# A change to a kernel

A Trainium2 kernel in Tile for eight cores. Each change is traced through the code before it is run; then its result is given, and at the end why.

## The inputs

From the reference program:

~~~python
D_MODEL = 1024
BATCH = 1
SEQ = 2048
DEPTH = 1
MEM_LEN = 256
CHUNK = 64
EPS = 1e-6
MLSTM_HEADS = 4
MLSTM_W = D_MODEL // 2
MLSTM_HD = MLSTM_W // MLSTM_HEADS
CONV_W = 4
F_BIAS_LO = 3.0
F_BIAS_HI = 6.0
GLA_HEADS = 4
GLA_WV = D_MODEL // 2
GLA_WK = GLA_WV // 2
GLA_DK = GLA_WK // GLA_HEADS
GLA_DV = GLA_WV // GLA_HEADS
GLA_RANK = 16
GLA_TAU = 16.0
XATTN_HEADS = 4
XATTN_HD = D_MODEL // XATTN_HEADS
D_FF = 4 * D_MODEL
IN_SPLITS = [MLSTM_W, MLSTM_W, MLSTM_W, MLSTM_W, MLSTM_HEADS, MLSTM_HEADS,
             GLA_WK, GLA_WK, GLA_WV, GLA_WV, GLA_RANK]
D_IN = sum(IN_SPLITS)
IN_SPLIT_IDX = [int(c) for c in np.cumsum(IN_SPLITS)[:-1]]
MIX_W = MLSTM_W + GLA_WV
kernel_name = 'hybrid_mlstm_gla_block'
_drawn_inputs = setup_float32
def setup_float32(seed: int = 0) -> dict:
    key = jax.random.key(0)
    ks = jax.random.split(key, 24)
    f32 = jnp.float32
    def nrm(k, shape, scale):
        return jax.random.normal(k, shape, f32) * scale
    def gain(k, shape):
        return 1.0 + 0.01 * jax.random.normal(k, shape, f32)
    f_bias = (jnp.linspace(F_BIAS_LO, F_BIAS_HI, MLSTM_HEADS, dtype=f32)[None]
              + nrm(ks[6], (DEPTH, MLSTM_HEADS), 0.01))
    return {
        'x': nrm(ks[0], (BATCH, SEQ, D_MODEL), 1.0),
        'mem': nrm(ks[1], (BATCH, MEM_LEN, D_MODEL), 1.0),
        'mix_norm_g': gain(ks[2], (DEPTH, D_MODEL)),
        'w_in': nrm(ks[3], (DEPTH, D_MODEL, D_IN), D_MODEL ** -0.5),
        'conv_w': nrm(ks[4], (DEPTH, CONV_W, 2 * MLSTM_W), CONV_W ** -0.5),
        'conv_b': nrm(ks[5], (DEPTH, 2 * MLSTM_W), 0.01),
        'mlstm_i_b': nrm(ks[7], (DEPTH, MLSTM_HEADS), 0.1),
        'mlstm_f_b': f_bias,
        'mlstm_norm_g': gain(ks[8], (DEPTH, MLSTM_W)),
        'gla_wa2': nrm(ks[9], (DEPTH, GLA_RANK, GLA_WK), GLA_RANK ** -0.5),
        'gla_ba': nrm(ks[10], (DEPTH, GLA_WK), 0.1),
        'gla_norm_g': gain(ks[11], (DEPTH, GLA_WV)),
        'w_out': nrm(ks[12], (DEPTH, MIX_W, D_MODEL), MIX_W ** -0.5),
        'xattn_norm_g': gain(ks[13], (DEPTH, D_MODEL)),
        'mem_norm_g': gain(ks[14], (DEPTH, D_MODEL)),
        'wq_x': nrm(ks[15], (DEPTH, D_MODEL, D_MODEL), D_MODEL ** -0.5),
        'wk_x': nrm(ks[16], (DEPTH, D_MODEL, D_MODEL), D_MODEL ** -0.5),
        'wv_x': nrm(ks[17], (DEPTH, D_MODEL, D_MODEL), D_MODEL ** -0.5),
        'wo_x': nrm(ks[18], (DEPTH, D_MODEL, D_MODEL), D_MODEL ** -0.5),
        'mlp_norm_g': gain(ks[19], (DEPTH, D_MODEL)),
        'w1': nrm(ks[20], (DEPTH, D_MODEL, D_FF), D_MODEL ** -0.5),
        'w2': nrm(ks[21], (DEPTH, D_FF, D_MODEL), D_FF ** -0.5),
        'final_norm_g': gain(ks[22], (D_MODEL,)),
    }
def setup_float32(seed=0):
    import zlib
    import numpy as np
    out = dict(_drawn_inputs(seed))
    spreads = {}
    factors = {'mix_norm_g': 5.368,
     'conv_b': 64.0,
     'mlstm_i_b': 64.0,
     'mlstm_norm_g': 200.0,
     'gla_ba': 3.067,
     'gla_norm_g': 35.018,
     'xattn_norm_g': 23.447,
     'mem_norm_g': 24.349,
     'mlp_norm_g': 177.225,
     'final_norm_g': 178.351}
    for name, (base, spread) in spreads.items():
        noise = np.random.default_rng([zlib.crc32(name.encode()), seed]).standard_normal(out[name].shape)
        drawn = base * np.exp(spread * noise) if base else spread * noise
        out[name] = __import__('jax').numpy.asarray(drawn.astype(out[name].dtype))
    for name, factor in factors.items():
        out[name] = (out[name] * factor).astype(out[name].dtype)
    return out
def setup_inputs():
    return {k: jnp.asarray(v).astype(jnp.bfloat16) for k, v in setup_float32(0).items()}
~~~

## The kernel

This version passes the check below. Parts that the changes do not touch are left out, as marked.

~~~python
import math
from concourse import mybir
import concourse.bass as bass
A = mybir.AluOpType
AF = mybir.ActivationFunctionType
AX = mybir.AxisListType
BF = mybir.dt.bfloat16
F32 = mybir.dt.float32
H16 = mybir.dt.float16
LN16 = math.log(16.0)
EPS = 1e-6
NEG = -1.0e30
LNC = math.log(0.25 * 128 ** -0.5)
PE = mybir.EngineType.PE
PL = mybir.EngineType.Pool
CORE = ("core_a", "core_b", "hbm")
def input_shard_spec():
    return {
        "wk_x": (None, None, CORE),
        "wv_x": (None, None, CORE),
    }
def kernel(tc, ins, outs):
    nc = tc.nc
    out = outs[0]
    G = [list(range(8))]
    ds = bass.ds
    x = ins["x"][0]
    mem = ins["mem"][0]
    w_in = ins["w_in"][0]
    nc.scalar.preload_act_table_set("natural_log_exp_and_others")
    pid = nc.partition_id()
    with tc.sbuf_pool(name="cst", bufs=1) as cst, \
            tc.sbuf_pool(name="wp", bufs=1) as wp, \
            tc.psum_pool(name="ps", bufs=1) as ps:
        def mm_bank(name):
            return ps.tile([128, 512], F32, name=name, tag="mm", bufs=4)
        def tp_bank(name):
            return ps.tile([128, 8, 128], H16, name=name, tag="tp", bufs=2)
        def sm_bank(name):
            return ps.tile([128, 512], F32, name=name, tag="sm", bufs=2)
        mx_cm = tc.sbuf_pool(name="mix", bufs=1)
        mx_ = mx_cm.__enter__()
        wk = mx_
        DV, AC = mybir.EngineType.DVE, mybir.EngineType.Activation
        ms0 = tc.manual_schedule(engines={PE, PL, DV, AC})
        ms0.__enter__()
        xt = cst.tile([128, 2, 1024], BF, name="xt")
        for t in range(2):
            nc.sync.dma_start(out=xt[:, t, :], in_=x[ds(pid * 256 + t * 128, 128), :])
        xh = mx_.tile([3, 1024], BF, name="xh", tag="wks")
        nc.sync.dma_start(out=xh[:], in_=x[ds((pid * 256 + 2045) % 2048, 3), :])
        ptab = cst.tile([128, 16], F32, name="ptab")
        nc.vector.memset(ptab[:, 0:8], 1.0)
        nc.vector.memset(ptab[:, 8:16], 0.0)
        half = cst.tile([128, 16], F32, name="half")
        nc.vector.memset(half[:], -0.5)
        epsc = cst.tile([128, 1], F32, name="epsc")
        nc.vector.memset(epsc[:], EPS)
        mask01 = mx_.tile([128, 384], H16, name="mask01")
        nc.vector.memset(mask01[:], 1.0)
        ident = cst.tile([128, 128], BF, name="ident")
        nc.gpsimd.memset(ident[:], 1.0)
        nc.gpsimd.affine_select(out=ident[:], in_=ident[:], pattern=[[-1, 128]], compare_op=A.is_equal, fill=0.0,
                                base=0, channel_multiplier=1)
        identh = cst.tile([128, 128], H16, name="identh")
        nc.vector.tensor_copy(identh[:], ident[:])
        identf = cst.tile([128, 128], F32, name="identf")
        nc.vector.tensor_copy(identf[:], ident[:])
        vec = cst.tile([50, 128], BF, name="vec")
        vec2 = cst.tile([32, 128], BF, name="vec2")
        voff = {}
        rows = [0, 0]
        def vload(which, key, ap, n):
            row = rows[which]
            nc.gpsimd.dma_start(out=(vec, vec2)[which][row:row + n, :], in_=ap)
            voff[key] = row + 50 * which
            rows[which] += n
        vload(0, "mixg", ins["mix_norm_g"].rearrange("o (k p) -> (o k) p", p=128), 8)
        vload(0, "ba", ins["gla_ba"].rearrange("o (k p) -> (o k) p", p=128), 2)
        vload(0, "cw", ins["conv_w"][0].rearrange("j (k p) -> (j k) p", p=128), 32)
        vload(0, "cb", ins["conv_b"].rearrange("o (k p) -> (o k) p", p=128), 8)
        W_ga = mx_.tile([128, 8, 16], BF, name="w_ga")
        nc.gpsimd.dma_start(out=W_ga[:], in_=w_in[:, 3592:3608].rearrange("(k p) c -> p k c", p=128))
        ifb = mx_.tile([4, 2], BF, name="ifb")
        nc.gpsimd.dma_start(out=ifb[:, 0:1], in_=ins["mlstm_i_b"].rearrange("o h -> h o"))
        nc.gpsimd.dma_start(out=ifb[:, 1:2], in_=ins["mlstm_f_b"].rearrange("o h -> h o"))
        wa2 = mx_.tile([16, 256], BF, name="wa2")
        nc.gpsimd.dma_start(out=wa2[:], in_=ins["gla_wa2"][0])
        for o in (0, 256):
            nc.gpsimd.affine_select(out=mask01[:, o:o + 128], in_=mask01[:, o:o + 128], pattern=[[1, 128]],
                                    compare_op=A.is_ge, fill=0.0, base=0, channel_multiplier=-1)
        vload(1, "memg", ins["mem_norm_g"].rearrange("o (k p) -> (o k) p", p=128), 8)
        vload(1, "mng", ins["mlstm_norm_g"].rearrange("o (k p) -> (o k) p", p=128), 4)
        vload(1, "gng", ins["gla_norm_g"].rearrange("o (k p) -> (o k) p", p=128), 4)
        vload(1, "xg", ins["xattn_norm_g"].rearrange("o (k p) -> (o k) p", p=128), 8)
        vload(1, "mlpg", ins["mlp_norm_g"].rearrange("o (k p) -> (o k) p", p=128), 8)
        LV = cst.tile([128, 8, 2, 256], H16, name="LV", tag="x1")
        nc.gpsimd.memset(LV[:, 0:6], 0.0)
        RING = 9
        def chunk(name, pieces, shape=None):
            t = wp.tile([128, 8, 512], BF, name=name, tag="ring", bufs=RING)
            v = t if shape is None else t[:].rearrange("p a b -> p (a b)")[:, 0:shape[0] * shape[1]].rearrange(
                "p (a b) -> p a b", a=shape[0])
            for (dst, src) in pieces:
                nc.sync.dma_start(out=v[:, dst[0]:dst[1], :], in_=src)
            return v
        def colchunk(name, w, c0, n, parts=4):
            step = 8 // parts
            return chunk(name, [((i * step, (i + 1) * step),
                                 w[i * step * 128:(i + 1) * step * 128, c0:c0 + n].rearrange("(k p) c -> p k c", p=128))
                                for i in range(parts)], shape=(8, n))
        W_b = colchunk("w_gq_if", w_in, 2048, 264)
        W_mv = colchunk("w_mv", w_in, 1024, 512)
        W_mk = colchunk("w_mk", w_in, 512, 512)
        W_gv = colchunk("w_gv", w_in, 2568, 512)
        W_gk = colchunk("w_gk", w_in, 2312, 256)
        W_mq = colchunk("w_mq", w_in, 0, 512)
        W_mo = colchunk("w_mo", w_in, 1536, 512)
        W_gr = colchunk("w_gr", w_in, 3080, 512)
        memkv = wp.tile([128, 8, 512], BF, name="memkv", tag="ring", bufs=RING)
        memkvf = memkv[:].rearrange("p a b -> p (a b)")
        memt = memkvf[:, 0:2048].rearrange("p (t d) -> p t d", t=2)
        wkv = memkvf[:, 2048:4096].rearrange("p (w k c) -> p w k c", w=2, k=8)
        nc.sync.dma_start(out=memt, in_=mem.rearrange("(t p) d -> p t d", p=128))
        nc.sync.dma_start(out=wkv[:, 0], in_=ins["wk_x"][0].rearrange("(k p) c -> p k c", p=128))
        nc.sync.dma_start(out=wkv[:, 1], in_=ins["wv_x"][0].rearrange("(k p) c -> p k c", p=128))
        fg = cst.tile([128, 1024], BF, name="fg")
        wu = mm_bank("wu")
        for i in range(40):
            nc.tensor.matmul(wu[:, 0:128], lhsT=ident[:], rhs=ident[:], start=True, stop=True)
        pm = cst.tile([128, 8], F32, name="pm")
        nc.vector.tensor_copy(pm[:], ptab[:, ds(8 - pid, 8)])
        ones4 = mx_.tile([4, 128], F32, name="ones4")
        nc.vector.memset(ones4[:], 1.0)
        onesg = mx_.tile([128, 256], F32, name="onesg")
        nc.vector.memset(onesg[:], 1.0)
        gW = mx_.tile([128, 8, 80], BF, name="gW")
        nc.vector.memset(gW[:], 0.0)
        Rt = mx_.tile([128, 256], F32, name="Rt")
        nc.vector.memset(Rt[:], 0.0)
        vA = mx_.tile([128, 2, 4, 129], H16, name="vA")
        nc.vector.memset(vA[:, :, :, 128:129], 1.0)
        Sb = mx_.tile([128, 2, 256], H16, name="Sb")
        nc.vector.memset(Sb[:], 0.0)
        vT = cst.tile([128, 84], F32, name="vT")
        vTb = cst.tile([128, 84], BF, name="vTb")
        def vecT(src, c0, n):
            vps = ps.tile([128, 8, 128], BF, name=f"vps{c0}", tag="tp", bufs=2)
            nc.tensor.transpose(vps[:, 0, 0:n], src[0:n, :], ident[0:n, 0:n])
            nc.vector.tensor_copy(vT[:, c0:c0 + n], vps[:, 0, 0:n])
            nc.vector.tensor_copy(vTb[:, c0:c0 + n], vT[:, c0:c0 + n])
        vecT(vec, 0, 50)
        def vcol(key, i=0):
            return vT[:, voff[key] + i:voff[key] + i + 1]
        def rstd_of(ss, n, scale, name, P=128):
            r = wk.tile([P, n], F32, name=name)
            nc.vector.tensor_scalar(out=r[:], in0=ss, scalar1=scale, scalar2=EPS, op0=A.mult, op1=A.add)
            nc.gpsimd.tensor_tensor(out=r[:], in0=r[:], in1=half[0:P, 0:n], op=A.pow)
            return r
        junk = cst.tile([128, 1024], H16, name="junk")
        def tr_evac(xs, dst, gkey, name, P=128, ks=range(8), nd=5, idt=None, dt=H16):
            tp = ps.tile([128, 8, 128], dt, name=name + "_tp", tag="tp", bufs=2)
            ks = list(ks)
            for k in ks:
                nc.tensor.transpose(tp[:, k, 0:P], xs[:, k * 128:(k + 1) * 128], (identh if idt is None else idt)[0:P, 0:P])
            g0 = voff[gkey]
            k0 = ks[0]
            if nd:
                nc.vector.tensor_tensor(out=dst[:, k0:k0 + nd], in0=tp[:, k0:k0 + nd, 0:P],
                                        in1=vTb[:, g0 + k0:g0 + k0 + nd].unsqueeze(2).to_broadcast([128, nd, P]),
                                        op=A.mult)
            for k in ks[nd:]:
                nc.scalar.activation(dst[:, k], tp[:, k, 0:P], AF.Copy, scale=vT[:, g0 + k:g0 + k + 1])
        def norm_xs(src, name, P=128, sq_dve=False, early=False):
            ss = wk.tile([P, 1], F32, name=name + "_ss")
            xs = wk.tile([P, 1024], H16, name=name + "_xs", tag="xs3" if P == 3 else "xs128", bufs=1 if P == 3 else 2)
            if sq_dve:
                nc.vector.scalar_tensor_tensor(out=xs[:], in0=src, scalar=1.0, in1=src, op0=A.mult, op1=A.mult,
                                               accum_out=ss[:])
            else:
                nc.scalar.activation(junk[0:P, :], src, AF.Square, accum_out=ss[:])
            if early:
                r = wk.tile([P, 1], F32, name=name + "_r")
                nc.scalar.activation(r[:], ss[:], AF.Ln, scale=1.0 / 1024, bias=epsc[0:P, :])
                nc.scalar.activation(r[:], r[:], AF.Exp, scale=-0.5)
            else:
                r = rstd_of(ss[:], 1, 1.0 / 1024, name + "_r", P)
            if P == 3:
                nc.vector.tensor_tensor(out=r[:], in0=r[:], in1=pm[0:3, 0:1], op=A.mult)
            nc.vector.tensor_scalar(out=xs[:], in0=src, scalar1=r[:, 0:1], scalar2=None, op0=A.mult)
            return xs
        hT = mx_.tile([128, 8, 260], H16, name="hT", tag="t4c")
        xss0 = [norm_xs(xt[:, t, :], f"xn{t}", sq_dve=(t == 1), early=True) for t in range(2)]
        xsh = norm_xs(xh[:], "xnh", P=3, early=True)
        for t in range(2):
            tr_evac(xss0[t], hT[:, :, 4 + t * 128:132 + t * 128], "mixg", f"xn{t}")
        tr_evac(xsh, hT[:, :, 1:4], "mixg", "xnh", P=3, nd=8)
        ifbf = mx_.tile([4, 2], F32, name="ifbf")
        nc.vector.tensor_copy(ifbf[:], ifb[:])
        nc.vector.tensor_copy(gW[:, :, 64:80], W_ga[:])
        nc.vector.tensor_copy(gW[:, :, 0:4], W_b[:, :, 0:4])
        nc.vector.tensor_copy(gW[:, :, 32:36], W_b[:, :, 4:8])
        ms0.__exit__(None, None, None)
        EXK = cst.tile([128, 8, 512], H16, name="EXK")
        EXS = mx_.tile([128, 8, 772], H16, name="EXS")
        EXA = mx_.tile([128, 8, 10], F32, name="EXA")
        with tc.collective(replica_groups=G, shared_outs=[EXK[:], EXS[:], EXA[:]], sems=3) as cc:
            semS, semK, semA = cc.sems
            ms = tc.manual_schedule(engines={PE, PL})
            ms.__enter__()
            def conv_proj(W, h, ci, dst, name):
# ... lines 212 to 215 left out
                y = wk.tile([128, 256], F32, name=name + "_y", tag="cy", bufs=2)
# ... lines 217 to 220 left out
                th = wk.tile([128, 256], F32, name=name + "_th", tag="cth", bufs=2)
                ta = nc.scalar.activation(th[:], y[:], AF.Tanh, scale=0.5)
                return ta, nc.vector.scalar_tensor_tensor(out=dst, in0=th[:], scalar=1.0, in1=y[:], op0=A.add, op1=A.mult)
            def pair_proj(W, c0, dst, scale, name):
                u = mm_bank(name + "_u")
                for c in range(2):
                    for k in range(8):
                        nc.tensor.matmul(u[:, c * 256:(c + 1) * 256], lhsT=W[:, k, c0 + c * 128:c0 + (c + 1) * 128],
                                         rhs=hT[:, k, 4:260], start=(k == 0), stop=(k == 7))
                nc.scalar.activation(dst[:].rearrange("p c t -> p (c t)"), u[:], AF.Copy, scale=scale)
            def tok_proj(W, t, name, evac):
                u = mm_bank(name)
                for k in range(8):
                    nc.tensor.matmul(u[:], lhsT=hT[:, k, 4 + t * 128:132 + t * 128], rhs=W[:, k, :], start=(k == 0),
                                     stop=(k == 7))
                evac(u)
            kT = mx_.tile([128, 4, 256], H16, name="kT")
            qT = mx_.tile([128, 4, 256], H16, name="qT")
            gkT = mx_.tile([128, 2, 256], H16, name="gkT")
            gqT = mx_.tile([128, 2, 256], H16, name="gqT")
            gv = mx_.tile([128, 2, 512], H16, name="gv")
            vecT(vec2, 50, 32)
            def mv(t):
                tok_proj(W_mv, t, f"mv{t}", lambda u: nc.scalar.copy(
                    vA[:, t, :, 0:128], u[:].rearrange("p (h e) -> p h e", h=4)))
            def gvp(t):
                tok_proj(W_gv, t, f"gv{t}", lambda u: nc.scalar.copy(gv[:, t, :], u[:]))
            def kproj(h):
                return conv_proj(W_mk, h, 4 + h, kT[:, h, :], f"k{h}")
# ... lines 250 to 252 left out
            gaT = mx_.tile([16, 256], H16, name="gaT")
            nc.scalar.copy(gaT[:], gps[64:80, 0:256])
            irow = mx_.tile([4, 256], F32, name="irow")
            nc.vector.tensor_scalar(out=irow[:], in0=gps[0:4, 0:256], scalar1=ifbf[:, 0:1], scalar2=None, op0=A.add)
            zrow = mx_.tile([4, 256], F32, name="zrow")
# ... lines 258 to 263 left out
            def log_sigmoid(z, shape, name):
                az = wk.tile(shape, F32, name=name + "_a", **({"tag": "garg", "bufs": 2} if shape[0] == 128 else {}))
                nc.scalar.activation(az[:], z, AF.Abs)
                nc.scalar.activation(az[:], az[:], AF.Exp, scale=-1.0)
                nc.scalar.activation(az[:], az[:], AF.Ln, bias=1.0)
                ls = az
                nc.vector.scalar_tensor_tensor(out=ls[:], in0=z, scalar=0.0, in1=az[:], op0=A.min, op1=A.subtract)
                return ls
            lf = log_sigmoid(zrow[:], [4, 256], "lf")
            zg = wk.tile([128, 512], F32, name="zg", tag="garg", bufs=2)
# ... lines 274 to 277 left out
            Frow = mx_.tile([4, 256], F32, name="Frow")
            nc.vector.tensor_tensor_scan(out=Frow[:], data0=onesg[0:4, :], data1=lf[:], initial=0.0, op0=A.mult, op1=A.add)
            nc.vector.tensor_tensor(out=Rt[0:4, :], in0=irow[:], in1=Frow[:], op=A.subtract)
            Arow = mx_.tile([4, 256], F32, name="Arow")
            nc.vector.tensor_tensor_scan(out=Arow[:], data0=Rt[0:4, :], data1=Rt[0:4, :], initial=NEG, op0=A.max,
                                         op1=A.max)
            nAr = mx_.tile([4, 256], F32, name="nAr")
            nc.vector.tensor_scalar(out=nAr[:], in0=Arow[:], scalar1=-1.0, scalar2=None, op0=A.mult)
            NB = mx_.tile([128, 4, 256], F32, name="NB", tag="NB")
            NB2 = mx_.tile([128, 4, 128], F32, name="NB2")
            nAd = nc.dram_tensor("nAd", [1, 4, 256], F32)
# ... lines 289 to 291 left out
            Bc = mx_.tile([128, 2, 256], F32, name="Bc")
# ... lines 293 to 299 left out
            fadiag = mx_.tile([4, 8], F32, name="fadiag")
# ... lines 301 to 306 left out
            mine = mx_.tile([128, 772], H16, name="mine")
            minef = mx_.tile([128, 10], F32, name="minef")
            nc.vector.tensor_copy(minef[:, 0:8], cps[:, 256:264])
            cols = mx_.tile([128, 2, 96], F32, name="cols")
# ... lines 311 to 314 left out
            wcol = mx_.tile([128, 2, 4], F32, name="wcol")
# ... lines 316 to 319 left out
            nc.vector.tensor_copy(minef[:, 8:10], Bc[:, :, 255])
            incA = cc.remote_dma_broadcast_einops(EXA[:], minef[:], remote_sem=semA, repeat="R p f -> S p R f")
            gvp(1)
            kproj(2)
# ... lines 324 to 326 left out
            for half_ in (128, 64, 32):
                n = 128 // half_
                Bv = Bc[:].rearrange("p c (n two s) -> p (c n) two s", two=2, s=half_)
                arg = wk.tile([128, 2 * n, 2, half_], F32, name=f"ga{half_}", tag="garg", bufs=2)
# ... lines 331 to 333 left out
                E = wk.tile([128, 2 * n, 2, half_], H16, name=f"gE{half_}", tag=f"gE{half_}")
# ... lines 335 to 337 left out
            argd = wk.tile([128, 16, 32], F32, name="gad", tag="garg", bufs=2)
# ... lines 339 to 343 left out
            bl16 = mx_.tile([128, 2], F32, name="bl16")
            nc.vector.tensor_scalar(out=bl16[:], in0=minef[:, 8:10], scalar1=1.0 / 16, scalar2=None, op0=A.mult)
            kwT = wk.tile([128, 2, 256], H16, name="kwT")
# ... lines 347 to 349 left out
            kw = wk.tile([128, 2, 2, 128], H16, name="kw", tag="xs3")
# ... lines 351 to 355 left out
            wks = mx_.tile([128, 2, 4, 128], H16, name="wks", tag="wks")
# ... lines 357 to 375 left out
            for hp in range(2):
# ... lines 377 to 384 left out
                else:
                    st_last = nc.vector.tensor_copy(mine[:, hp * 258:(hp + 1) * 258], st[:, 0:258])
            incS = cc.remote_dma_broadcast_einops(EXS[:], mine[:], remote_sem=semS, repeat="R p f -> S p R f")
            for (dst, src) in ((NB2[:], NB[:, :, 128:256]), (NB[:, :, 0:128], NB[:, :, 0:128])):
                nc.gpsimd.affine_select(out=dst, in_=src, pattern=[[0, 4], [1, 128]], compare_op=A.is_ge, fill=NEG,
                                        base=0, channel_multiplier=-1)
            with tc.issue_after(st_act.ins):
                mxs = [norm_xs(memt[:, t, :], f"mn{t}") for t in range(2)]
            cc.wait_inc(semA, incA, acquire=[EXA[:]])
            with tc.issue_after(st_last.ins):
                sc = EXA
                dec = mx_.tile([128, 8, 6], F32, name="dec")
# ... lines 397 to 399 left out
                Gs = mx_.tile([128, 9, 6], F32, name="Gs")
# ... lines 401 to 403 left out
                L = mx_.tile([128, 8, 4], F32, name="L")
                nc.vector.tensor_tensor(out=L[:], in0=sc[:, :, 0:4], in1=sc[:, :, 4:8], op=A.add)
                nc.vector.tensor_tensor(out=L[:], in0=L[:], in1=Gs[:, 1:9, 0:4], op=A.add)
                pneg = mx_.tile([128, 8], F32, name="pneg")
                nc.vector.tensor_scalar(out=pneg[:], in0=pm[:], scalar1=-1.0, scalar2=-NEG, op0=A.add, op1=A.mult)
                nc.vector.tensor_tensor(out=L[:], in0=L[:], in1=pneg[:].unsqueeze(2).to_broadcast([128, 8, 4]), op=A.add)
                m_in = mx_.tile([128, 4], F32, name="m_in")
                nc.vector.reduce_max(out=m_in[:], in_=L[:].rearrange("p j h -> p h j"), axis=AX.X)
                nc.vector.tensor_tensor(out=m_in[:], in0=m_in[:], in1=Gs[:, 0, 0:4], op=A.max)
                wj = mx_.tile([128, 8, 6], F32, name="wj")
# ... lines 414 to 419 left out
            ab = mx_.tile([128, 2, 3, 4], F32, name="ab")
            Ap = mx_.tile([128, 2, 4], F32, name="Ap")
# ... lines 422 to 432 left out
            dg = mx_.tile([128, 7, 6, 128], H16, name="dg")
# ... lines 434 to 444 left out
            with tc.issue_after(eafter.ins):
                for h in range(4):
                    E = wk.tile([128, 384], H16, name=f"E{h}", tag="E", bufs=4)
# ... lines 448 to 450 left out
            tmo = mx_.tile([128, 2, 512], H16, name="tmo")
            ggr = mx_.tile([128, 2, 512], H16, name="ggr")
            def mo_evac(t, u):
                nc.scalar.activation(tmo[:, t, :], u[:], AF.Tanh, scale=0.5)
                nc.vector.tensor_scalar(out=tmo[:, t, :], in0=tmo[:, t, :], scalar1=1.0, scalar2=None, op0=A.add)
            def mo(t):
                tok_proj(W_mo, t, f"mo{t}", lambda u: mo_evac(t, u))
            def gr_evac(t, u):
                th = wk.tile([128, 512], H16, name="grth", tag="grth", bufs=2)
                nc.scalar.activation(th[:], u[:], AF.Tanh, scale=0.5)
                nc.vector.scalar_tensor_tensor(out=ggr[:, t, :], in0=th[:], scalar=1.0, in1=u[:], op0=A.add, op1=A.mult)
            Ps = []
            def scoresT(h):
                sT = mm_bank(f"sT{h}")
                nc.tensor.matmul(sT[:, 0:256], lhsT=kT[:, h, 0:128], rhs=qT[:, h, 0:256], start=True, stop=True)
                nc.tensor.matmul(sT[:, 256:384], lhsT=kT[:, h, 128:256], rhs=qT[:, h, 128:256], start=True, stop=True)
                P = Es[h]
                nc.vector.scalar_tensor_tensor(out=P[:], in0=sT[:, 0:384], scalar=math.exp(LNC), in1=Es[h][:],
                                               op0=A.mult, op1=A.mult)
                Ps.append(P)
# ... lines 471 to 476 left out
            numl = mx_.tile([128, 2, 4, 129], F32, name="numl")
            for h in range(4):
                P = Ps[h]
# ... lines 480 to 487 left out
            for half_ in (128, 64, 32):
                E = gargs[half_]
# ... lines 490 to 498 left out
            Eq = wk.tile([128, 16, 32], BF, name="Eq", tag="gE128")
            nc.scalar.activation(Eq[:], argd[:], AF.Exp, scale=1.0 / 16)
            Ek = wk.tile([128, 16, 32], BF, name="Ek", tag="gE64")
# ... lines 502 to 508 left out
            E0_ = wk.tile([128, 2, 256], H16, name="E0_", tag="gE32")
            nc.scalar.activation(E0_[:], Bc[:], AF.Exp, scale=1.0 / 16)
            q0 = mx_.tile([128, 2, 256], H16, name="q0")
            nc.vector.scalar_tensor_tensor(out=q0[:], in0=E0_[:], scalar=16.0, in1=gqT[:], op0=A.mult, op1=A.mult)
            def hs(tile_, h, a, b):
                p0 = (h % 2) * 64
                return tile_[p0:p0 + 64, h // 2, a:b]
            kw_ = dict(skip_group_check=True)
            PG = mx_.tile([128, 4, 384], H16, name="PG")
            for h in range(4):
                AT = mm_bank(f"AT{h}")
# ... lines 520 to 539 left out
            mT = mx_.tile([128, 8, 256], H16, name="mT", tag="t4a")
            for t in range(2):
                tr_evac(mxs[t], mT[:, :, t * 128:(t + 1) * 128], "memg", f"mn{t}", nd=4)
            mo(1)
            cc.wait_inc(semS, incS, acquire=[EXS[:]])
            Cb = mx_.tile([128, 4, 129], H16, name="Cb")
            cb0 = sm_bank("cb0")
# ... lines 547 to 557 left out
            x1 = cst.tile([128, 2, 1024], F32, name="x1", tag="x1")
            gm0 = voff["mng"]
            gmf = cst.tile([128, 8], F32, name="gmf")
            nc.vector.tensor_scalar(out=gmf[:], in0=vT[:, gm0:gm0 + 8], scalar1=0.5, scalar2=None, op0=A.mult)
            gmh = cst.tile([128, 8], BF, name="gmh")
            nc.vector.tensor_scalar(out=gmh[:], in0=vT[:, gm0:gm0 + 8], scalar1=0.5, scalar2=None, op0=A.mult)
            ys = []
            nums = wk.tile([128, 2, 4, 129], F32, name="nums", tag="NB")
            def ymix(t):
                y = wk.tile([128, 1024], H16, name=f"y{t}", tag="xs128", bufs=2)
# ... lines 568 to 588 left out
                ss = wk.tile([128, 8], F32, name=f"hss{t}")
# ... lines 590 to 594 left out
                rs = wk.tile([128, 8], F32, name=f"hr{t}")
# ... lines 596 to 598 left out
                rd = wk.tile([128, 4], F32, name=f"rd{t}")
# ... lines 600 to 606 left out
                for h in range(4):
                    nc.vector.scalar_tensor_tensor(out=y[:, 512 + h * 128:640 + h * 128],
                                                   in0=og[:, h * 128:(h + 1) * 128], scalar=rs[:, 4 + h:5 + h],
                                                   in1=ggr[:, t, h * 128:(h + 1) * 128], op0=A.mult, op1=A.mult)
                for h in range(4):
                    nc.vector.scalar_tensor_tensor(out=y[:, h * 128:(h + 1) * 128], in0=num[:, h, 0:128],
                                                   scalar=rs[:, h:h + 1], in1=tmo[:, t, h * 128:(h + 1) * 128],
                                                   op0=A.mult, op1=A.mult)
            ymix(0)
            minek = cst.tile([128, 512], H16, name="minek")
            kvp = mm_bank("kvp")
            for k in range(8):
                nc.tensor.matmul(kvp[:, 0:256], lhsT=wkv[:, 0, k, :], rhs=mT[:, k, :], start=(k == 0), stop=(k == 7))
            for t in range(2):
                for k in range(8):
                    nc.tensor.matmul(kvp[:, 256 + t * 128:384 + t * 128], lhsT=mT[:, k, t * 128:(t + 1) * 128],
                                     rhs=wkv[:, 1, k, :], start=(k == 0), stop=(k == 7))
            nc.scalar.copy(minek[:], kvp[:])
            incK = cc.remote_dma_broadcast_einops(EXK[:], minek[:], remote_sem=semK, repeat="R p f -> S p R f")
            tok_proj(W_gr, 1, "gr1", lambda u: gr_evac(1, u))
            ymix(1)
            W_o = [colchunk(f"w_out{i}", ins["w_out"][0], i * 512, 512) for i in range(2)]
            W_q = [colchunk(f"w_q{i}", ins["wq_x"][0], i * 512, 512) for i in range(2)]
            W_xo = [colchunk(f"w_xo{i}", ins["wo_x"][0], i * 512, 512) for i in range(2)]
            W_1 = [colchunk(f"w1_{i}", ins["w1"][0], i * 512, 512) for i in range(8)]
            yT = mx_.tile([128, 2, 8, 128], H16, name="yT", tag="t4a")
            def y_tr(t):
                tp = tp_bank(f"yt{t}")
                for k in (4, 5, 6, 7, 0, 1, 2, 3):
                    nc.tensor.transpose(tp[:, k, :], ys[t][:, k * 128:(k + 1) * 128], identh[:])
                for k in (4, 5, 6):
                    nc.scalar.activation(yT[:, t, k], tp[:, k], AF.Copy, scale=gmf[:, k:k + 1])
                nc.vector.tensor_tensor(out=yT[:, t, 7:8], in0=tp[:, 7:8],
                                        in1=gmh[:, 7:8].unsqueeze(2).to_broadcast([128, 1, 128]), op=A.mult)
                nc.vector.tensor_tensor(out=yT[:, t, 0:4], in0=tp[:, 0:4],
                                        in1=gmh[:, 0:4].unsqueeze(2).to_broadcast([128, 4, 128]), op=A.mult)
            xT = cst.tile([128, 2, 8, 128], H16, name="xT")
            def wout(t):
                sp = wk.tile([128, 2], F32, name=f"x1ss{t}")
                for i in range(2):
                    o = mm_bank(f"wo{t}{i}")
                    for k in (4, 5, 6, 7, 0, 1, 2, 3):
                        nc.tensor.matmul(o[:], lhsT=yT[:, t, k, :], rhs=W_o[i][:, k, :], start=(k == 4), stop=(k == 3))
                    xv = x1[:, t, i * 512:(i + 1) * 512]
                    nc.vector.tensor_tensor(out=xv, in0=o[:], in1=xt[:, t, i * 512:(i + 1) * 512], op=A.add)
                    nc.scalar.activation(junk[:, 0:512], xv, AF.Square, accum_out=sp[:, i:i + 1])
                return rms2(sp, f"x1r{t}")
            def rms2(sp, name):
                r = wk.tile([128, 1], F32, name=name)
                nc.vector.tensor_scalar(out=r[:], in0=sp[:, 0:1], scalar1=1.0 / 1024, scalar2=EPS, op0=A.mult, op1=A.add)
                nc.vector.scalar_tensor_tensor(out=r[:], in0=sp[:, 1:2], scalar=1.0 / 1024, in1=r[:], op0=A.mult,
                                               op1=A.add)
                nc.gpsimd.tensor_tensor(out=r[:], in0=r[:], in1=half[:, 0:1], op=A.pow)
                return r
            xss = {}
            def x1_scale(t, r):
                xs = wk.tile([128, 1024], H16, name=f"x1s{t}", tag="xs128", bufs=2)
                nc.vector.tensor_scalar(out=xs[:], in0=x1[:, t, :], scalar1=r[:, 0:1], scalar2=None, op0=A.mult)
                xss[t] = xs
            y_tr(0)
            x1_scale(0, wout(0))
            y_tr(1)
            x1_scale(1, wout(1))
            for t in range(2):
                tr_evac(xss[t], xT[:, t], "xg", f"x1n{t}")
            cc.wait_inc(semK, incK, acquire=[EXK[:]])
        ms.__exit__(None, None, None)
        mx_cm.__exit__(None, None, None)
        late_cm = tc.sbuf_pool(name="late", bufs=1, reuse_waits="tile")
        late = late_cm.__enter__()
        wk = late
        ms = tc.manual_schedule(engines={PE})
        ms.__enter__()
        qx = late.tile([128, 2, 8, 128], H16, name="qx")
        aT = late.tile([128, 2, 8, 128], H16, name="aT")
        x2 = x1
        x2T = late.tile([128, 2, 8, 128], BF, name="x2T")
        hT1 = late.tile([128, 32, 2, 128], BF, name="hT1")
        sm = wk.tile([128, 2, 4], F32, name="smx")
        mx = wk.tile([128, 2, 4], F32, name="mx")
        Pms = [wk.tile([128, 4, 256], H16, name=f"Pm{t}") for t in range(2)]
        def wq(t, i):
            q_ = mm_bank(f"xq{t}{i}")
            for c in range(4):
                for k in range(8):
                    nc.tensor.matmul(q_[:, c * 128:(c + 1) * 128], lhsT=W_q[i][:, k, c * 128:(c + 1) * 128],
                                     rhs=xT[:, t, k, :], start=(k == 0), stop=(k == 7))
            nc.scalar.copy(qx[:, t, i * 4:(i + 1) * 4, :].rearrange("p c t -> p (c t)"), q_[:])
        def scores(t, i):
            s_ = mm_bank(f"sc{t}{i}")
            for h2 in range(2):
                h = i * 2 + h2
                for c in range(2):
                    nc.tensor.matmul(s_[:, h2 * 256:(h2 + 1) * 256], lhsT=qx[:, t, 2 * h + c, :],
                                     rhs=EXK[:, 2 * h + c, 0:256], start=(c == 0), stop=(c == 1))
            m_ = mx[:, t, i * 2:i * 2 + 2]
            nc.vector.reduce_max(out=m_, in_=s_[:].rearrange("p (h m) -> p h m", h=2), axis=AX.X)
            nc.vector.tensor_scalar(out=m_, in0=m_, scalar1=-1.0 / 16, scalar2=None, op0=A.mult)
            for h2 in range(2):
                h = i * 2 + h2
                nc.scalar.activation(Pms[t][:, h, :], s_[:, h2 * 256:(h2 + 1) * 256], AF.Exp, bias=mx[:, t, h:h + 1],
                                     scale=1.0 / 16, accum_out=sm[:, t, h:h + 1])
            nc.vector.reciprocal(sm[:, t, i * 2:i * 2 + 2], sm[:, t, i * 2:i * 2 + 2])
            for h2 in range(2):
                h = i * 2 + h2
                nc.vector.tensor_scalar(out=Pms[t][:, h, :], in0=Pms[t][:, h, :], scalar1=sm[:, t, h:h + 1],
                                        scalar2=None, op0=A.mult)
        def attend(t):
            tp = tp_bank(f"pt{t}")
            PT = wk.tile([128, 8, 128], H16, name=f"PT{t}", tag="PT", bufs=2)
            for h in range(4):
                for m in range(2):
                    nc.tensor.transpose(tp[:, h * 2 + m, :], Pms[t][:, h, m * 128:(m + 1) * 128], identh[:])
                if h == 1:
                    nc.vector.tensor_copy(PT[:, 0:4], tp[:, 0:4])
            nc.scalar.copy(PT[:, 4:8], tp[:, 4:8])
            for i in range(2):
                a_ = mm_bank(f"av{t}{i}")
                for c in range(4):
                    d = i * 4 + c
                    h = d // 2
                    for m in range(2):
                        nc.tensor.matmul(a_[:, c * 128:(c + 1) * 128],
                                         lhsT=EXK[:, d, 256 + m * 128:384 + m * 128], rhs=PT[:, h * 2 + m, :],
                                         start=(m == 0), stop=(m == 1))
                (nc.scalar.copy if i == 0 else nc.vector.tensor_copy)(
                    aT[:, t, i * 4:(i + 1) * 4, :].rearrange("p c t -> p (c t)"), a_[:])
        r2 = {}
        def xo(t):
            sp = wk.tile([128, 2], F32, name=f"x2ss{t}")
            xb = wk.tile([128, 1024], BF, name=f"x2b{t}")
            for i in range(2):
                o = mm_bank(f"xo{t}{i}")
                for k in range(8):
                    nc.tensor.matmul(o[:], lhsT=aT[:, t, k, :], rhs=W_xo[i][:, k, :], start=(k == 0), stop=(k == 7))
                xv = x2[:, t, i * 512:(i + 1) * 512]
                nc.vector.tensor_tensor(out=xv, in0=o[:], in1=xv, op=A.add)
                nc.scalar.copy(xb[:, i * 512:(i + 1) * 512], xv)
            for i in range(2):
                nc.scalar.activation(junk[:, 0:512], x2[:, t, i * 512:(i + 1) * 512], AF.Square,
                                     accum_out=sp[:, i:i + 1])
            r = wk.tile([128, 1], F32, name=f"x2r{t}")
            nc.vector.tensor_scalar(out=r[:], in0=sp[:, 0:1], scalar1=1.0 / 1024, scalar2=EPS, op0=A.mult, op1=A.add)
            nc.vector.scalar_tensor_tensor(out=r[:], in0=sp[:, 1:2], scalar=1.0 / 1024, in1=r[:], op0=A.mult, op1=A.add)
            nc.vector.reciprocal(r[:], r[:])
            r2[t] = r
            return xb
        def x2tr(t, xb):
            for i in range(2):
                tr_evac(xb, x2T[:, t], "mlpg", f"x2n{t}{i}", ks=range(i * 4, i * 4 + 4), nd=3 - i, idt=ident, dt=BF)
        def w1(t):
            for i in range(8):
                h_ = mm_bank(f"h1_{t}{i}")
                for c in range(4):
                    for k in range(8):
                        nc.tensor.matmul(h_[:, c * 128:(c + 1) * 128], lhsT=W_1[i][:, k, c * 128:(c + 1) * 128],
                                         rhs=x2T[:, t, k, :], start=(k == 0), stop=(k == 7))
                r_ = wk.tile([128, 512], BF, name="relu", tag="relu", bufs=3)
                nc.scalar.activation(r_[:], h_[:], AF.Relu)
                nc.vector.tensor_tensor(out=hT1[:, i * 4:(i + 1) * 4, t, :],
                                        in0=r_[:].rearrange("p (c t) -> p c t", c=4),
                                        in1=r_[:].rearrange("p (c t) -> p c t", c=4), op=A.mult)
        wq(0, 0)
        wq(0, 1)
        wq(1, 0)
        scores(0, 0)
        scores(0, 1)
        wq(1, 1)
        scores(1, 0)
        attend(0)
        scores(1, 1)
        xb0 = xo(0)
        attend(1)
        x2tr(0, xb0)
        xb1 = xo(1)
        W_2 = [chunk(f"w2_{i}", [((j, j + 1), ins["w2"][0][i * 512 + j * 128:i * 512 + (j + 1) * 128, :].rearrange(
            "(k p) c -> p k c", p=128)) for j in range(4)], shape=(4, 1024)) for i in range(8)]
        w1(0)
        x2tr(1, xb1)
        w1(1)
        OUTS = [wp.tile([128, 8, 512], BF, name=f"OUT{i}", tag="ring", bufs=RING) for i in range(4)]
        with tc.collective(replica_groups=G, shared_outs=[o_[:] for o_ in OUTS], sems=4) as cc:
            for t in range(2):
                sp = wk.tile([128, 2], F32, name=f"fss{t}")
                for i in range(2):
                    ob = mm_bank(f"o2_{t}{i}")
                    for c in range(32):
                        nc.tensor.matmul(ob[:], lhsT=hT1[:, c, t, :], rhs=W_2[c // 4][:, c % 4, i * 512:(i + 1) * 512],
                                         start=(c == 0), stop=(c == 31))
                    xv = x2[:, t, i * 512:(i + 1) * 512]
                    nc.vector.scalar_tensor_tensor(out=xv, in0=ob[:], scalar=r2[t][:, 0:1], in1=xv, op0=A.mult, op1=A.add)
                    nc.scalar.activation(junk[:, 0:512], xv, AF.Square, accum_out=sp[:, i:i + 1])
                r = rms2(sp, f"fr{t}")
                fo = wk.tile([128, 1024], BF, name=f"fo{t}")
                for i in range(2):
                    sl = slice(i * 512, (i + 1) * 512)
                    nc.vector.scalar_tensor_tensor(out=fo[:, sl], in0=x2[:, t, sl], scalar=r[:, 0:1], in1=fg[:, sl],
                                                   op0=A.mult, op1=A.mult)
                    O_ = OUTS[t * 2 + i]
                    sem = cc.sems[t * 2 + i]
                    inc = cc.remote_dma_broadcast_einops(O_[:], fo[:, sl], remote_sem=sem, repeat="R p f -> S p R f")
                    cc.wait_inc(sem, inc, acquire=[O_[:]])
                    nc.sync.dma_start(
                        out=out[0].rearrange("(r t p) d -> t p r d", t=2, p=128)[t, :, :, sl], in_=O_[:])
        ms.__exit__(None, None, None)
        late_cm.__exit__(None, None, None)
~~~

## The check

Each version is built for the chip and then run in the instruction-level simulator with its race detector on. The run must end, and the outputs must be finite and agree with the reference within bounds. A version can fail by a data race, a semaphore race, a deadlock, NaN or inf, wrong values, a read of memory that it has not written, or a refusal by the build. The simulator fills memory that was never written with NaN and refuses most reads of bytes that still belong to an earlier tile. Tile gives a tile its slot at its first write; tiles of one tag take their slots in the order in which the code first writes them, while other ready work may be reordered; a deadlock over slots is found when the kernel is built.

## Change 1, to the kernel above

~~~diff
--- before.py
+++ after.py
@@ -1,6 +1,9 @@
 import math
 from concourse import mybir
 import concourse.bass as bass
+from concourse.libnrt import PhysicalAddress
+from concourse.replica_groups import logical_to_physical_core_id
+from concourse.kernels.custom_comms.operand import get_peer_info
 A = mybir.AluOpType
 AF = mybir.ActivationFunctionType
 AX = mybir.AxisListType
@@ -804,8 +807,15 @@
                                                    op0=A.mult, op1=A.mult)
                     O_ = OUTS[t * 2 + i]
                     sem = cc.sems[t * 2 + i]
-                    inc = cc.remote_dma_broadcast_einops(O_[:], fo[:, sl], remote_sem=sem, repeat="R p f -> S p R f")
-                    cc.wait_inc(sem, inc, acquire=[O_[:]])
+                    for arm in tc.SwitchCoreId([PL], n=128):
+                        rank = arm.logical % 8
+                        base = arm.logical - rank
+                        peers = [PhysicalAddress.from_phys(logical_to_physical_core_id(base + q), node_id=arm.pa.node_id) for q in range(8)]
+                        to0 = [get_peer_info(p_, peers[0]) for p_ in peers]
+                        cc.remote_dma(O_[:, rank, :], fo[:, sl], remote_sem=sem, pid=to0[rank].peer_pid,
+                                      routing_id=to0[rank].peer_routing_id, dma_engine_mask=to0[rank].peer_dma_mask)
+                        if rank == 0:
+                            cc.wait_inc(sem, sum(bin(p_.peer_dma_mask).count("1") for p_ in to0), acquire=[O_[:]])
                     nc.sync.dma_start(
                         out=out[0].rearrange("(r t p) d -> t p r d", t=2, p=128)[t, :, :, sl], in_=O_[:])
         ms.__exit__(None, None, None)
~~~

### Trace

1. The diff, in its order.
 - Imports: `PhysicalAddress`, `logical_to_physical_core_id` and `get_peer_info` are added. They touch no memory.
 - Last collective: `remote_dma_broadcast_einops(O_[:], fo[:, sl], ...)` and the `cc.wait_inc` that every core ran are removed.
 - Added: a switch over 128 core ids on the Pool engine, with one `cc.remote_dma` per arm, `O_[:, rank, :]` from `fo[:, sl]`, on semaphore `cc.sems[t * 2 + i]`.
 - Added: a `cc.wait_inc` only under `if rank == 0`.
 - Unchanged after it: `nc.sync.dma_start(out=..., in_=O_[:])`. The buffers are the four OUT tiles of tag "ring" (9 slots); no tile, tag, PSUM bank or size changes.

2. Arm arithmetic. Logical core 0: `rank = 0 % 8 = 0`, `base = 0`. Core 3: rank 3, base 0. Core 7: rank 7, base 0. Core 127: rank 7, base 120. `peers` holds the eight cores from base, so `peers[0]` is the group's rank 0. This agrees with `G = [list(range(8))]` for cores 0 to 7. The arms for 8 to 127 are built but are not taken in an eight-core run.

3. Shapes. `O_` is [128, 8, 512] BF and `O_[:, rank, :]` is [128, 512]; `fo[:, sl]` is [128, 512] BF. Sizes and dtypes match, so there is no cast. Both sides lie in SBUF and have 128 partitions. The index runs 0..7 over a dimension of 8. The operands are sound.

4. Where do the sends go? `to0 = [get_peer_info(p_, peers[0]) for p_ in peers]` gives, for each sender, its route to rank 0. The send takes `pid=to0[rank].peer_pid` and `routing_id=to0[rank].peer_routing_id`. With the pair read as source then peer, rank 3 sends to rank 0, and rank 0 sends to itself. All eight sends go to one core. The removed broadcast had `repeat="R p f -> S p R f"`: each sender's block went to all receivers, at the sender's index.

5. Bytes per core after the change, for OUT0 (t=0, i=0). Core 0 receives blocks 0 to 7, 8 x 512 columns on 128 partitions, which is the whole tile. Core 1 receives no block, and neither does core 7. Before the change, each of the eight cores received eight blocks. OUT1 (0,1), OUT2 (1,0) and OUT3 (1,1) follow the same pattern.

6. Is the count on rank 0 consistent? The wait is `sum(bin(p_.peer_dma_mask).count("1") for p_ in to0)`: one unit per engine of each sender's mask, over eight senders. Each send is issued with that same mask. The Trainium skill states that each participating DMA engine posts a strongly ordered +1 after its data, and that only the full count means that all has landed. If a remote send posts one per mask bit, the full sum means all eight blocks are in. What a remote send adds to its semaphore is not printed, so this is left as likely. Each of the four semaphores serves one tile, so increments for OUT0 cannot fill a wait for OUT1.

7. Could rank 0's store pass its wait? The store reads `O_[:]`, and the wait on rank 0 names `acquire=[O_[:]]`. The wait sits in an arm of the switch and the store follows the switch. Tile orders accesses to one tile, so on core 0 the store follows the acquire. On core 0 the data path closes.

8. Who writes `O_` on core 1 before `in_=O_[:]` is read there? Candidates in the printed lines: the tile calls `OUTS = [wp.tile(...)]` write nothing; `shared_outs=[o_[:] for o_ in OUTS]` declares the destination; the send of core 1 writes core 0's copy; the seven other sends also write core 0's copy. No memset or other write to OUTS is printed. The store stands outside the switch, at the level of the `for i` loop, so core 1 executes it, with no condition on rank.

9. What lies in those bytes on core 1? Tiles of tag "ring" in first-write order: eight input-weight chunks (0-7), `memkv` (8), `W_o` (9-10), `W_q` (11-12), `W_xo` (13-14), `W_1` (15-22), `W_2` (23-30), OUT0 to OUT3 (31-34). With nine slots taken in turn, OUT0 reuses the slot of number 22, `W_1[7]`; OUT1 the slot of `W_2[0]`; OUT2 that of `W_2[1]`; OUT3 that of `W_2[2]`. All were filled by `chunk` loads. So core 1 has old weight bytes in all 128 x 8 x 512 positions of OUT0. They are finite and not fresh NaN, and they belong to an earlier tile. The check refuses such a read.

10. Would the missing wait on core 1 stop it anyway? Ranks 1 to 7 have no `wait_inc`, so nothing blocks for ever on a count that never arrives. Their store can issue as soon as the slot has passed to `O_` and Tile's local order allows it. No remote write lands on that copy, so a race is not the form the fault takes; the read meets the old contents on every schedule.

11. Could the store on cores 1 to 7 be harmless because only core 0's result counts? The passing code makes every core store all 2048 rows: `"(r t p) d -> t p r d"` with t=2, p=128 gives r=8. No output sharding spec is printed. Whichever copy is compared, the refused read happens on the way, as the simulator runs the store on those cores. If the read were let through, cores 1 to 7 would store weights, which are finite wrong values in their copies.

12. Deadlock through slots? OUT1 waits for `W_2[0]`, last read by the t=1 matmuls on PE, which need no Pool work issued after OUT1's send: `r2` is computed on Vector, and `ob` is evacuated by Vector. The switch on Pool adds no PE dependency. The `rms2` for t=1 runs its pow on Pool after the OUT1 send, while the t=1 matmuls come before it. No cycle is seen in the printed lines.

13. Neighbours on Pool: `rms2` issues `nc.gpsimd.tensor_tensor(... op=A.pow)` into `r`, Vector scales into `fo`, then the send reads `fo[:, sl]`. That chain runs through tracked tiles and is unchanged. Sends on the other cores read `fo`, which nothing rewrites; `fo0` and `fo1` are separate tiles.

14. Weighing. The routing, indices and rank 0's count look deliberate and close as far as printed. The store on ranks 1 to 7 does not close: its tile receives no byte on those cores, and its slot last held weight chunks. That is certain on every schedule. Wrong values come only if the read is let through, and a build refusal of the switch arms is possible but unsupported. The forecast is a refused read of another tile's bytes at the first output store on a core other than rank 0.

Verdict before the run: it reads memory that it has not written, or goes out of bounds (chance of passing: 22 in 100).

### Result

The version read memory that it had not written, or went out of bounds.

~~~text
concourse.bass_interp.WorkerFailure: Worker process crashed during simulation: 2 (exit code 1), 3 (exit code 1), 5 (exit code 1), 6 (exit code 1), 7 (exit code 1), 8 (exit code 1)
Worker 2 raised RuntimeError: Attempt to read data for sbuf tensor OUT0_2300 (id: 210) accessed memory that's potentially conflicting with
- w1_7_1211 (line 104, id: 161)
(The other workers' errors are in this exception's `raised`, and on stderr.)
~~~

## Trying a fix

Steps 8 and 9 found this: the store outside `if rank == 0` reads `O_`. The message's OUT0_2300 (id 210) is that tile, and w1_7_1211 (line 104, id 161) is the ring slot's previous `W_1[7]`. Worker 2, likely core 1, receives nothing; the store belongs to rank 0 alone.

~~~diff
--- before.py
+++ after.py
@@ -817,6 +817,6 @@
                         if rank == 0:
                             cc.wait_inc(sem, sum(bin(p_.peer_dma_mask).count("1") for p_ in to0), acquire=[O_[:]])
-                    nc.sync.dma_start(
-                        out=out[0].rearrange("(r t p) d -> t p r d", t=2, p=128)[t, :, :, sl], in_=O_[:])
+                            nc.gpsimd.dma_start(
+                                out=out[0].rearrange("(r t p) d -> t p r d", t=2, p=128)[t, :, :, sl], in_=O_[:])
         ms.__exit__(None, None, None)
         late_cm.__exit__(None, None, None)
~~~

Only the rank that receives all eight blocks reads `O_`, after the count announced in its own arm. The store moves to the Pool queue because the switch covers only `PL`. The Pool wait on one tile needs only sends that other cores issue earlier, so no cycle is seen. The main risk is that the check also compares the outputs of cores 1 to 7, which now stay unwritten; an unproven route or count could also fail. Chance of passing: 62 in 100.

The patched version passed the check.

The run confirms that keeping the store on rank 0 removes the refused read (not run on a chip). This cures the fault and keeps the gather. Cores 1 to 7 now store nothing, and the check accepted that. The patch gives up the sync queue: Pool work that rank 0 issues after a store, such as its later sends, now queues behind that store. The forecast's "needs only sends that other cores issue earlier" is false: the count covers eight senders, rank 0's own send included.

## Why change 1 failed

The deciding rule comes from the check: most reads of bytes that still belong to an earlier tile are refused, and the store's read of `O_` is one of them. Before the change the broadcast filled all eight blocks of `O_` on every core, so the store could stand outside any condition on rank.

Here `cc.wait_inc` announces a count and brings no data. A reader after the join waits for the largest count over the arms, to which the join pads the others; that padding brings no data to ranks 1 to 7.

On a chip (not run) ranks 1 to 7 would store old weights to their view of `out`. Whether that harms the result depends on whether `out` is shared or only rank 0's copy counts, which is not printed.

The trace in hindsight. Steps 4, 5, 8 and 9 decided it. Recounted, the ring numbers hold (15-22, 23-30, 31-34), as do r=8 for 2048 rows and the 512 columns per block. Step 10 gives a false reason: the store after the join does wait, on ranks 1 to 7 too, for the count that rank 0's arm announced, and it passes because the join pads the other arms up to that count; its conclusion, that nothing blocks and the old contents are read, stands. Step 6 left open what a remote send adds to the semaphore. The patched version keeps the same send and the same sum and passed, so that doubt is settled for the simulator. Step 9's slots for OUT1 to OUT3 are not confirmed by the message, which names OUT0 only. Step 12's absence of a slot cycle agrees with the patched version, which was built and ran to its end. Step 11's wrong stores were not run.

To carry over. When a broadcast to every core becomes a send to one core, check that each later read of the destination tile runs only on a core where the bytes it reads have been written for that tile, by the send or by another write.
